# A change to a kernel

A Trainium2 kernel in raw Bass. Each change is traced through the code before it is run; then its result is given, and at the end why.

## The inputs

From the reference program:

~~~python
D_MODEL = 1024
BATCH = 1
SEQ = 512
DEPTH = 2
CHUNK = 64
HEAD_DIM = 64
GROUP_WIDTH = D_MODEL // 4
N_HEADS = GROUP_WIDTH // HEAD_DIM
ROPE_THETA = 10000.0
NEG_INF = -1e30
A_PREV_CHUNKS = 8
REL_CLIP = 128
MLA_NOPE_DIM = HEAD_DIM
MLA_ROPE_DIM = HEAD_DIM // 2
MLA_V_DIM = HEAD_DIM
MLA_Q_RANK = 192
MLA_KV_RANK = 128
Q_BLOCK = 128
SWA_WINDOW = 128
SWA_PREV_CHUNKS = SWA_WINDOW // CHUNK
SWA_KV_HEADS = 2
MEM_LEN = 256
MEM_HEADS = 4
SPLIT_WIDTHS = (
    GROUP_WIDTH, GROUP_WIDTH, GROUP_WIDTH, GROUP_WIDTH,
    MLA_Q_RANK, MLA_KV_RANK, MLA_ROPE_DIM, GROUP_WIDTH,
    GROUP_WIDTH, SWA_KV_HEADS * HEAD_DIM, SWA_KV_HEADS * HEAD_DIM, GROUP_WIDTH,
    GROUP_WIDTH, GROUP_WIDTH,
)
PROJ_WIDTH = sum(SPLIT_WIDTHS)
MIX_WIDTH = D_MODEL
FOURIER_WIDTH = MIX_WIDTH // 2
N_HEADS_2 = (MIX_WIDTH - FOURIER_WIDTH) // HEAD_DIM
N_KV_HEADS = 2
KV_GROUP = N_HEADS_2 // N_KV_HEADS
WINDOW = 128
BLOCK = 128
D_FF = 2816
CONV_WIDTH = 3
EPS = 1e-6
def setup_inputs(seed=0):
    out = dict(first_inputs(seed))
    for name, value in second_inputs(seed + 1).items():
        if name != "x":
            out[name + "_2"] = value
    return out
def setup_inputs(seed=0):
    import zlib
    import numpy as np
    out = dict(_drawn_inputs(seed))
    spreads = {}
    factors = {'rel_bias': 5.623,
     'mla_q_norm': 8.0,
     'w_uq': 2.736,
     'mla_kv_norm': 8.0,
     'swa_sinks': 8.0,
     'norm1_2': 3.302,
     'b_fourier_2': 3.193,
     'q_norm_2': 7.105,
     'k_norm_2': 7.786,
     'sink_2': 8.0,
     'g_fourier_out_2': 6.106,
     'g_attn_out_2': 5.27,
     'norm2_2': 5.481,
     'conv_b_2': 5.363}
    for name, (base, spread) in spreads.items():
        noise = np.random.default_rng([zlib.crc32(name.encode()), seed]).standard_normal(out[name].shape)
        drawn = base * np.exp(spread * noise) if base else spread * noise
        out[name] = __import__('jax').numpy.asarray(drawn.astype(out[name].dtype))
    for name, factor in factors.items():
        out[name] = (out[name] * factor).astype(out[name].dtype)
    return out
~~~

## The kernel

This version passes the check below. Parts that the changes do not touch are left out, as marked.

~~~python
from contextlib import ExitStack
import numpy as np
import concourse.bass as bass
from concourse import mybir
ALU = mybir.AluOpType
ACT = mybir.ActivationFunctionType
AX = mybir.AxisListType
F32 = mybir.dt.float32
F32R = mybir.dt.float32r
I32 = mybir.dt.int32
P = 128
DEPTH = 2
TOK = 512
DM = 1024
KD = DM // P
TT = TOK // P
HD = 64
MEM = 256
FT = 22
HALVES = ((0, 12), (12, 10))
# ... lines 21 to 26 stand in the diff
NEG = -1e30
RING = 4
# ... lines 29 to 35 stand in the diff
    return 2 * k if l == 0 and k < 2 else l * B1_CHUNKS + 2 + k
def b2_chunk(l, k):
# ... lines 38 to 51 stand in the diff
                segs.append((c, early, UP_WIDTH, "up", l * FT, True, PIECES))
            segs.append((c + early, nf - early, UP_WIDTH, "up", l * FT + f0 + early, True, 1))
            segs.append((c + nf, KD, nf * P, f"down{n}", l * KD, True, 1))
# ... lines 55 to 58 left out
AHEAD = 12
CHUNK_CQ, CHUNK_CV, CHUNK_U, CHUNK_CG, CHUNK_BG = 8, 9, 10, 11, 12
# ... lines 61 to 73 stand in the diff
        units += [[], [], [], [("w", l, t)]]
    units += [[("lat_ms", l)]] + [[], [], [], [("w", l, "cq0")]]
    units += [[("lat_q", l), ("lat_kv", l)], [("rot", l, "ck"), ("rot", l, "kr")]] + [[], [], [], [("w", l, "cq1")]]
# ... lines 77 to 87 left out
def ring_plan():
    plan, uses, at = {}, [0] * 8, [0]
    def take(*names, banks=range(RING)):
        for name in names:
            b = banks[at[0] % len(banks)]
            plan[name] = (len(plan), b, uses[b])
            uses[b] += 1
            at[0] += 1
# ... lines 96 to 144 left out
    cols, at = {}, 0
    def add(name, n):
        nonlocal at
        cols[name] = (at, n)
# ... lines 149 to 179 left out
def build(nc, dram, out):
# ... lines 181 to 183 left out
    with ctx:
        base = -(-nc.sbuf_base // 64) * 64
        at = [base]
        def place(name, shape, dt, offset=None):
            size = int(np.prod(shape[1:])) * 4
            where = at[0] if offset is None else offset
            if offset is None:
                at[0] += -(-size // 32) * 32
            return nc.alloc_sbuf_tensor_at(name, shape, dt, offset=where)
        w_hi = place("w_hi", [P, 2, SLOT], F32R)
        w_stage = place("w_stage", [P, 2, SLOT], F32)
        w_lo = place("w_lo", [P, 2, SLOT], F32R)
# ... lines 196 to 199 left out
        probs = place("probs", [P, 3, TOK], F32)
# ... lines 201 to 222 left out
        rtok = place("rtok", [P, 8], F32)
        one_row = place("one_row", [P, 2], F32)
        union = at[0]
        km = place("km", [P, 2, MEM], F32, union)
        vm = place("vm", [P, 2, MEM], F32, union + 2048)
        o1 = [union + 4096]
        def place1(name, shape, dt=F32):
            t = place(name, shape, dt, o1[0])
            o1[0] += int(np.prod(shape[1:])) * 4
            return t
# ... lines 233 to 241 left out
        lat_h = place("lat_h", [P, 3, TOK], F32R, union + 4096)
        lat_l = place("lat_l", [P, 3, TOK], F32R, union + 4096 + 3 * TOK * 4)
        o1[0] = union
# ... lines 245 to 264 stand in the diff
        banks = [ctx.enter_context(nc.psum_tensor(f"ring{i}", [P, 512], F32)) for i in range(RING)]
        s_bank = [ctx.enter_context(nc.psum_tensor(f"scores{i}", [P, 512], F32)) for i in range(2)]
        o_bank = [ctx.enter_context(nc.psum_tensor(f"outs{i}", [P, 512], F32)) for i in range(2)]
        banks += s_bank + o_bank
        sems = {}
        def S(name):
            if name not in sems:
                sems[name] = ctx.enter_context(nc.semaphore(name))
            return sems[name]
        class Chain:
            def __init__(self, eng, name):
                self.eng, self.sem, self.n, self.i, self.per = eng, S(name), 0, None, 0
            def step(self, ins):
                self.n += 1
                ins.then_inc(self.sem, 1)
                self.eng.wait_ge(self.sem, self.n if self.i is None else self.i * self.per + self.n)
# ... lines 281 to 286 left out
        def bank(name):
            return banks[ring[name][1]]
        def wait_full(eng, name, i=None, per=0):
            v = ring[name][0] + 1
            eng.wait_ge(S("ring_full"), v if i is None else i * per + v)
        def freed(name):
            return S(f"ring_freed{ring[name][1]}")
        def wait_taken(eng, name, i=None, per=0):
            v = ring[name][2] + 1
            eng.wait_ge(freed(name), v if i is None else i * per + v)
# ... lines 297 to 300 left out
        def q_of(it):
            b, t, lo = it["branch"], it["pair"], 64 * it["par"]
            cols = slice(it["qt"] * P, it["qt"] * P + P)
# ... lines 304 to 306 left out
        def k_of(it, l):
            b, t, lo, cols = it["branch"], it["pair"], 64 * it["par"], slice(it["k0"] * P, (it["k0"] + it["nb"]) * P)
# ... lines 309 to 342 left out
        def _(sp):
# ... lines 344 to 361 left out
        def _(pool):
            pool.wait_ge(S("one_row_set"), 1)
            def split(slot, chunk, row, use, width, kind, reuse, by_act, pieces):
                if not by_act:
                    pool.wait_ge(S(f"w_landed{slot}"), use(0) * 16 + 16)
                    if reuse:
                        pool.wait_ge(S("w_used"), chunk(-1))
                    for n in range(pieces):
                        cols = slice(n * width // pieces, (n + 1) * width // pieces)
                        ins = nc.gpsimd.tensor_tensor(w_hi[:, slot, cols], w_stage[:, slot, cols],
                                                      one_row[:, 0:1].to_broadcast([P, width // pieces]), ALU.mult)
# ... lines 373 to 384 stand in the diff
        def _(pe):
            used = [False]
            def begin_chunk(c):
                pe.wait_ge(S("w_split"), c + 1)
                used[0] = not isinstance(c, int) or c >= 1
            def mm(o, lhs, rhs, start, stop, last=False):
                ins = nc.tensor.matmul(o, lhs, rhs, start=start, stop=stop, skip_group_check=True)
                if last:
                    ins.then_inc(S("ring_full"), 1)
                elif used[0]:
                    ins.then_inc(S("w_used"), 1)
                    used[0] = False
                return ins
            def r3(o, lh, ll, rh, rl, start, stop, last=False):
                mm(o, ll, rh, start, False)
                mm(o, lh, rl, False, False)
                mm(o, lh, rh, False, stop, last)
            def acquire(name, i=None, per=0):
                v = ring[name][2]
                if v > 0:
                    pe.wait_ge(freed(name), v if i is None else i * per + v)
                return bank(name)
# ... lines 407 to 585 left out
            def u_tile(l, c, t, ch, halves=False):
                o = acquire(("u", l, t, ch))
                for k in range(KD):
                    if halves and k == KD // 2:
                        yield
                    r3(o[:, 0:256], xh[:, k, t * P:t * P + P], xl[:, k, t * P:t * P + P],
# ... lines 592 to 639 stand in the diff
                if t == 0:
                    begin_chunk(c)
# ... lines 642 to 651 left out
            for l in range(DEPTH):
# ... lines 653 to 661 left out
                c0 = b1_chunk(l, 2) - 2
                with pe.Fori(0, AHEAD // 4 - 1) as i:
                    for s in range(2, 4):
                        begin_chunk(i * 2 + (c0 + s))
                        for t in range(2):
                            proj(("w", l, W_IN_TILES[2 * s + t]), (c0 + s) % 2, t, i, 1)
                pe.wait_ge(S("const_loaded"), 16 * 7)
# ... lines 669 to 675 stand in the diff
                        for t in range(2):
                            o = acquire(("wout", l, 2 * s + t), i, 1)
                            for n, k in enumerate(OUT_ORDER):
# ... lines 679 to 696 left out
            for l in range(DEPTH):
                c0 = b2_chunk(l, 0)
# ... lines 699 to 714 left out
                for j in range(TT):
                    ins = nc.tensor.transpose(o[:, j * P:j * P + P], tmp[:, 3, j * P:j * P + P], ident[:, :])
# ... lines 717 to 719 left out
                for t in range(5):
                    x = head_sq(t)
                    for j in range(TT):
                        ins = nc.tensor.matmul(o[:, 8 * t + 2 * j:8 * t + 2 * j + 2], x[:, j * P:j * P + P], head_ones[:, :],
# ... lines 724 to 735 left out
                pe.wait_ge(S("head_inv"), l + 1)
                o = acquire(("k_bc", l))
                for j in range(TT):
                    for h in range(2):
                        ins = nc.tensor.matmul(o[h * HD:h * HD + HD, j * P:j * P + P], head_inv[:, 4, j, h:h + 1].to_broadcast([P, HD]),
                                               ident[:, :], start=True, stop=True, skip_group_check=True)
                ins.then_inc(S("ring_full"), 1)
                attention(PAIRS[DEPTH + l], l, 2, fourier(l, c0))
                mean(("mix_ms", l), 0, y_squares[0:1], after("y_sum", 3 * l + 2), last=False)
                mean(("mix_ms", l), 4, ya_squares[0:1], after("ya_sum", 3 * l + 2), first=False)
# ... lines 746 to 752 stand in the diff
                        for t in range(2):
                            name = ("wo", l, 2 * s + t)
                            o = acquire(name, i, 1)
                            for k in range(KD):
                                if s + t == 0:
                                    pe.wait_ge(S("mix_split"), KD * (DEPTH + l) + k + 1)
                                r3(o[:, :], wtile(w_hi, (c + s) % 2, k, t), wtile(w_lo, (c + s) % 2, k, t), mix_h[:, k, :], mix_l[:, k, :],
                                   k == 0, k == KD - 1, k == KD - 1)
                c = c0 + 13
                for h, (f0, nf) in enumerate(HALVES):
                    first = 0
                    if h == 0:
                        first = 2
                        begin_chunk(c)
# ... lines 767 to 794 left out
        def _(act):
# ... lines 796 to 798 left out
                act.dma_start(dst, src).then_inc(S(name), 16)
            for k in range(0, KD, 2):
# ... lines 801 to 813 stand in the diff
                act.wait_ge(S(f"x_loaded{k // 2}"), 16)
                A(xh[:, k, :], xt[:, k, :], ACT.Copy).then_inc(S("x_hi"), 1)
                if k == 1:
                    act.wait_ge(S("w_landed0"), 16)
                    A(w_hi[:, 0, 0:HALF_SLOT], w_stage[:, 0, 0:HALF_SLOT], ACT.Copy).then_inc(S("first_hi"), 1)
                if k == 3:
                    A(w_hi[:, 0, HALF_SLOT:SLOT], w_stage[:, 0, HALF_SLOT:SLOT], ACT.Copy).then_inc(S("w_hi_done"), 1)
            round_chunk(1)
            def split_memory(l):
                act.wait_ge(S("mem_loaded"), 16 * (l + 1))
                for k in range(KD):
                    A(mem_h[:, k, :], mem_f[:, k, :], ACT.Copy).then_inc(S("mem_hi"), 1)
            split_memory(0)
            def take_memory(l, half, t):
                name = (("mk", "mv")[half], l, t)
                wait_full(act, name)
                A((km, vm)[half][:, t, :], bank(name)[:, 0:MEM], ACT.Copy).then_inc(freed(name), 1)
# ... lines 831 to 835 left out
            def attention(pairs, l, block, take_sums, after_out, between):
                N = len(pairs)
                for t in range(N + 4):
# ... lines 839 to 841 left out
                    if t < N:
                        for it in pairs[t]:
# ... lines 844 to 847 left out
                            A(probs[:, n % 3, 0:w], s_bank[it["par"]][:, 0:w], ACT.Exp, bias=per_row(neg_max, it),
                              scale=1.0 if it["branch"] == "M" else -1.0, accum_out=per_row(row_sum, it)).then_inc(S("exp_done"), 1)
# ... lines 850 to 867 left out
            for l in range(DEPTH):
# ... lines 869 to 1017 left out
                else:
                    for k in range(KD):
                        A(g[:, k, :], xt[:, k, :], ACT.Square).then_inc(S("norm_sq"), 1)
            for l in range(DEPTH):
                def norm_std(name, n=4, scale=1.0):
                    wait_full(act, name)
                    A(stat[:, 0:n], bank(name)[:, 0:n], ACT.Sqrt, bias=V("eps6"), scale=scale).then_inc(freed(name), 1)
                norm_std(("ms", 2 * l))
                for t in range(5):
                    name = ("q", l, t) if t < 4 else ("k", l)
                    wait_full(act, name)
                    A(head_sq(t), bank(name)[:, :], ACT.Square).then_inc(S("head_sq"), 1)
                    if t in (1, 3):
                        round_chunk(b2_chunk(l, 2 + t // 2))
                name = ("tv2", l)
                wait_full(act, name)
                A(v2[:, :, :], bank(name)[:, :].rearrange("p (j c) -> p j c", j=TT), ACT.Copy).then_inc(freed(name), 1)
# ... lines 1035 to 1084 stand in the diff
                    A(ya_squares[k], g[:, 4 + k, :], ACT.Square).then_inc(S("ya_sq"), 1)
                def take_sums(it):
                    evac(("bc", it["o"]), g[:, 4 + it["tile"], :])
                attention(PAIRS[DEPTH + l], l, 2, take_sums, square_pair, fourier())
                norm_std(("mix_ms", l), 8, 2.0)
# ... lines 1090 to 1096 stand in the diff
                    A(xh[:, k, :], xt[:, k, :], ACT.Copy, scale=V((gain, gl), k)).then_inc(S("x_hi"), 1)
# ... lines 1098 to 1112 stand in the diff
                            f = FT * l + f0 + first + s
                            taps = i * 2 + (f0 + first + s)
                            for v, kind in enumerate(("gate", "val")):
                                act.wait_ge(S("normed"), i * 4 + (2 * f + v + 1))
                                A(g[:, 4 * s + 2 + v, :], bank((kind, l, f0 + first + s))[:, :], ACT.Identity, bias=convw[:, l, taps, 4 * v + 3:4 * v + 4],
                                  scale=convw[:, l, taps, 4 * v + 1:4 * v + 2]).then_inc(S("tap_done"), 1)
# ... lines 1119 to 1123 left out
                            A(act_h[:, i * 2 + (first + s), :], o_bank[s][:, :], ACT.Copy).then_inc(S("act_hi"), 1)
# ... lines 1125 to 1153 left out
        def _(dve):
# ... lines 1155 to 1412 left out
            for l in range(DEPTH):
# ... lines 1414 to 1420 left out
                def sum_squares(name, squares, k):
                    dve.wait_ge(S(f"{name}_sq"), 4 * l + k + 1)
                    if k >= 2:
                        dve.wait_ge(S(f"{name}_sum"), 3 * l + k - 1)
                    v.tensor_tensor(squares[0], squares[0], squares[k], ALU.add).then_inc(S(f"{name}_sum"), 1)
# ... lines 1426 to 1442 left out
                v.tensor_tensor(tmp[:, 3, :], bank(name)[:, :], tmp[:, 0, :], ALU.mult).then_inc(freed(name), 1)
# ... lines 1444 to 1447 left out
                v.tensor_tensor(head_inv[:, :, :, :], bank(name)[:, 0:40].rearrange("p (t j h) -> p t j h", t=5, j=TT), inv2,
                                ALU.mult).then_inc(freed(name), 1)
                wait_taken(dve, name)
                dve.sem_inc(S("head_ms"), 1)
                for t in range(5):
# ... lines 1453 to 1457 left out
                    if t == 2:
                        dve.wait_ge(S("head_std"), l + 1)
                        step(v.reciprocal(head_inv[:, :, :, :], head_inv[:, :, :, :]))
                        v.tensor_scalar(head_inv[:, 0:4, :, :], head_inv[:, 0:4, :, :], -1.0, None, ALU.mult).then_inc(S("head_inv"), 1)
                dve.wait_ge(S("rope2_done"), 5 * l + 5)
# ... lines 1463 to 1515 stand in the diff
                        wait_taken(dve, ("bc", it["o"]))
                        dve.wait_ge(S("pv_done"), it["n"] + 1)
                        v.tensor_tensor(g[:, 4 + k, :], o_bank[it["o"] % 2][:, :], g[:, 4 + k, :], ALU.mult).then_inc(S("out_taken"), 1)
# ... lines 1519 to 1522 left out
                v.reciprocal(rtok[:, :], stat[:, :]).then_inc(S("mix_inv"), 1)
# ... lines 1524 to 1528 left out
                dve.sem_inc(freed(("yf_bc", l)), 1)
                dve.sem_inc(freed(("ya_bc", l)), 1)
                mix_lo(KD - 2)
                mix_lo(KD - 1)
                def add_residual(name, k):
                    wait_full(dve, name)
                    v.tensor_tensor(xt[:, k, :], xt[:, k, :], bank(name)[:, :], ALU.add).then_inc(freed(name), 1)
# ... lines 1536 to 1584 left out
def tiles_of(w):
    return np.ascontiguousarray(w.reshape(w.shape[0] // P, P, w.shape[1]).transpose(1, 0, 2))
def padded(a):
    a = a.reshape(P, -1)
    return np.concatenate([a, np.zeros((P, SLOT - a.shape[1]), np.float32)], 1)
def head_cols(heads, first=0):
    return np.concatenate([np.arange(first + h * HD, first + h * HD + HD) for h in heads])
def layouts(i):
# ... lines 1593 to 1595 left out
    mixed = []
    mem_kv = lambda l, half: padded(tiles_of(x["w_mem_kv"][l][:, half * 256:half * 256 + 256]))
    c_order = [0, 2, 1, 3]
    for l in range(DEPTH):
        w = x["w_in"][l]
        cols = {}
        for name, first in (("aq", 0), ("ak", 256), ("av", 512), ("ag", 768), ("bg", 1376), ("mq", 2400), ("mg", 2656)):
            for t in range(2):
                cols[f"{name}{t}"] = w[:, first + t * P:first + t * P + P]
        for name, first in (("cq", 1632), ("cg", 2144)):
# ... lines 1606 to 1623 left out
        rows = np.concatenate([np.arange(512), head_cols(c_order, 512), np.arange(768, 1024)])
# ... lines 1625 to 1627 left out
    w_order = [0, 4, 1, 5, 2, 6, 3, 7]
    s = np.arange(TOK)
# ... lines 1630 to 1636 stand in the diff
        for k in range(2):
# ... lines 1638 to 1646 stand in the diff
    f["mixed"] = np.stack(mixed)
    up = x["w_up_2"].reshape(DEPTH, KD, P, 2, FT, P)
# ... lines 1649 to 1678 left out
    cols, n = vector_columns()
# ... lines 1680 to 1695 left out
        put(("bf", l), by_tile(x["b_fourier_2"][l]))
# ... lines 1697 to 1717 left out
~~~

## The check

Each version is built for the chip and then run in the instruction-level simulator with its race detector on. The run must end, and the outputs must be finite and agree with the reference within bounds. A version can fail by a data race, a semaphore race, a deadlock, NaN or inf, wrong values, a read of memory that it has not written, or a refusal by the build. The simulator fills memory that was never written with NaN and refuses most reads of bytes that still belong to an earlier tile.

## Change 1, to the kernel above

~~~diff
--- before.py
+++ after.py
@@ -21,6 +21,9 @@
 BIAS_ROW = 640
 SEQF = 258
 SLOT = 2 * 2 * 516
+FOLDED = 256
+SIN_COLS, EDGE_ROW = 2 * SEQF, 2 * SEQF + 2 * FOLDED
+FOLD_COLS = 2 * TOK
 UP_WIDTH = 2 * KD * P
 HALF_SLOT = KD * P
 ALPHA = (2.0 * DEPTH) ** 0.25
@@ -29,7 +32,7 @@
 PIECES = 8
 SCALE_B = float((HD + HD // 2) ** -0.5)
 B1_CHUNKS = 19
-B2_FIRST, B2_CHUNKS = DEPTH * B1_CHUNKS, 13 + 12 + 8 + 10 + 8
+B2_FIRST, B2_CHUNKS = DEPTH * B1_CHUNKS, 12 + 12 + 8 + 10 + 8
 def mem_chunk(l, half):
     return 2 * half + 1 if l == 0 else l * B1_CHUNKS + half
 def b1_chunk(l, k):
@@ -38,14 +41,17 @@
     return B2_FIRST + l * B2_CHUNKS + k
 def segments():
     marks = [(0, True, 1), (b1_chunk(0, AHEAD // 2), True, PIECES), (b1_chunk(1, 0), True, 1),
-             (b1_chunk(1, AHEAD // 2), True, PIECES), (b2_chunk(0, 0), False, PIECES), (b2_chunk(0, 2), True, PIECES), (b2_chunk(0, 13), None, 0)]
+             (b1_chunk(1, AHEAD // 2), True, PIECES), (b2_chunk(0, 0), False, PIECES), (b2_chunk(0, 2), True, PIECES),
+             (b2_chunk(0, 7), "fold", PIECES), (b2_chunk(0, 8), True, PIECES), (b2_chunk(0, 12), None, 0)]
     segs = [(c, end - c, SLOT, "mixed", c, by_act, pieces) for (c, by_act, pieces), (end, _, _) in zip(marks, marks[1:])]
     for l in range(DEPTH):
         if l:
-            row = b2_chunk(0, 13) + 13 * (l - 1)
+            row = b2_chunk(0, 12) + 12 * (l - 1)
             segs.append((b2_chunk(l, 0), 2, SLOT, "mixed", row, True, 1))
-            segs.append((b2_chunk(l, 2), 11, SLOT, "mixed", row + 2, True, PIECES))
-        c = b2_chunk(l, 13)
+            segs.append((b2_chunk(l, 2), 5, SLOT, "mixed", row + 2, True, PIECES))
+            segs.append((b2_chunk(l, 7), 1, SLOT, "mixed", row + 7, "fold", PIECES))
+            segs.append((b2_chunk(l, 8), 4, SLOT, "mixed", row + 8, True, PIECES))
+        c = b2_chunk(l, 12)
         for n, (f0, nf) in enumerate(HALVES):
             early = 2 if n == 0 else 0
             if early:
@@ -61,13 +67,13 @@
 OUT_ORDER = [0, 1, 6, 7, 4, 5, 2, 3]
 def fourier_units(l):
     units = []
-    for c in range(2):
-        for t in range(TT):
-            if (c, t) >= (0, 2):
-                units += [[], [("u", l, t, c)]] if c == 0 else [[("u", l, t, c)]]
-    units += [[("A", l, f, c)] for f in range(4) for c in range(2)]
-    units += [[("Pj", l, j)] for j in range(4)] + [[("Qj", l, j)] for j in range(4)]
-    return units + [[], []] + [[("y", l, o)] for o in range(4)]
+    for n in range(2, 2 * TT):
+        units += [[], [("u", l, n % TT, n // TT)]]
+    units += [[], [("A", l, 1, 0)]] + [[("A", l, cs, i)] for cs, i in ((0, 0), (1, 1), (0, 1))]
+    units += [[("pq", l, n)] for n in range(5)]
+    for o in range(4):
+        units += [[("yP", l, o)], [("yQ", l, o)]]
+    return units
 def b1_units(l):
     units = []
     for t in ("bkv", "bq0", "bq1", "ck"):
@@ -245,20 +251,21 @@
         mix_h = place("mix_h", [P, KD, TOK], F32R, union)
         mix_l = place("mix_l", [P, KD, TOK], F32R, union + 16384)
         u_h, u_l = place1("u_h", [P, TT, TOK], F32R), place1("u_l", [P, TT, TOK], F32R)
-        a_h, a_l = place1("a_h", [P, 4, 2 * SEQF], F32R), place1("a_l", [P, 4, 2 * SEQF], F32R)
-        f_h = place("f_h", [P, 4, TOK], F32R, union)
-        f_l = place("f_l", [P, 4, TOK], F32R, union + 4 * TOK * 4)
+        a_h, a_l = place1("a_h", [P, 4, SEQF], F32R), place1("a_l", [P, 4, SEQF], F32R)
+        pq_h = place("pq_h", [P, 5, SEQF], F32R, union)
+        pq_l = place("pq_l", [P, 5, SEQF], F32R, union + 5 * SEQF * 4 + 24)
+        y_sq = place("y_sq", [P, 4, TOK], F32, union + 4 * TT * TOK * 2)
         act_h = place("act_h", [P, 12, TOK], F32R, union)
         act_l = place("act_l", [P, 12, TOK], F32R, union + 12 * TOK * 4)
         q2, k2, v2 = place1("q2", [P, 4, TOK]), place1("k2", [P, TOK]), place1("v2", [P, TT, P])
-        pj = place1("pj", [P, 4, SEQF])
-        sq = place1("sq", [P, 2, TOK])
-        head_inv = place("head_inv", [P, 5, TT, 2], F32, o1[0])
-        pj_sq = place("pj_sq", [P, 2, TOK], F32, o1[0] - (4 * SEQF + 2 * TOK) * 4)
-        y_squares = [sq[:, 0, :], sq[:, 1, :], pj_sq[:, 0, :], pj_sq[:, 1, :]]
+        eo = place1("eo", [P, 2, 3, P])
+        w_fold = place1("w_fold", [P, 2 * FOLD_COLS])
+        head_inv = place1("head_inv", [P, 5, TT, 2])
+        yp = place1("yp", [P, 2, SEQF])
+        y_squares = [y_sq[:, k, :] for k in range(4)]
         ya_squares = [tmp[:, 1, :], tmp[:, 2, :], tmp[:, 3, :], probs[:, 0, :]]
         def head_sq(t):
-            return (probs[:, 0, :], probs[:, 1, :], probs[:, 2, :], sq[:, 0, :], sq[:, 1, :])[t]
+            return (probs[:, 0, :], probs[:, 1, :], probs[:, 2, :], w_fold[:, 0:TOK], w_fold[:, TOK:2 * TOK])[t]
         def V(name, k=0, n=1, rows=slice(0, P)):
             c0 = vec_cols[name][0] + k
             return vec[rows, c0:c0 + n]
@@ -373,12 +380,23 @@
                     ins.then_inc(S("w_hi_done"), 1)
                 if not reuse and slot == 0:
                     return
+                source = w_stage[:, slot, :]
+                if by_act == "fold":
+                    source, width = w_fold, 2 * FOLD_COLS
+                    pool.wait_ge(S(f"w_landed{slot}"), use(0) * 16 + 16)
+                    for n in range(pieces):
+                        first = n % (pieces // 2) * 2 * FOLD_COLS // pieces
+                        cols = slice(first, first + 2 * FOLD_COLS // pieces)
+                        mirrored = slice(FOLD_COLS + first, FOLD_COLS + first + 2 * FOLD_COLS // pieces)
+                        ins = nc.gpsimd.tensor_tensor(w_fold[:, mirrored if 2 * n >= pieces else cols], w_stage[:, slot, cols],
+                                                      w_stage[:, slot, mirrored], ALU.subtract if 2 * n >= pieces else ALU.add)
+                    ins.then_inc(S("w_folded"), 1)
                 pool.wait_ge(S("w_hi_done"), chunk(1))
                 if not reuse:
                     pool.wait_ge(S("w_split"), 1)
                 for n in range(pieces):
                     cols = slice(n * width // pieces, (n + 1) * width // pieces)
-                    ins = nc.gpsimd.tensor_tensor(w_lo[:, slot, cols], w_stage[:, slot, cols], w_hi[:, slot, cols].bitcast(F32), ALU.subtract)
+                    ins = nc.gpsimd.tensor_tensor(w_lo[:, slot, cols], source[:, cols], w_hi[:, slot, cols].bitcast(F32), ALU.subtract)
                 ins.then_inc(S("w_split"), 1)
             stream_loop(pool, split)
         @block.tensor
@@ -592,48 +610,69 @@
                        w_hi[:, c % 2, k * 256:k * 256 + 256], w_lo[:, c % 2, k * 256:k * 256 + 256],
                        k == 0, k == KD - 1, k == KD - 1)
             def fourier(l, c0):
-                for ch in range(2):
-                    if ch == 1:
+                for n in range(2, 2 * TT):
+                    if n == TT:
                         begin_chunk(c0 + 4)
-                    for t in range(TT):
-                        if (ch, t) >= (0, 2):
-                            yield from u_tile(l, c0 + 3 + ch, t, ch, halves=ch == 0)
-                            yield
+                    yield from u_tile(l, c0 + 3 + n // TT, n % TT, n // TT, halves=True)
+                    yield
                 c = c0 + 5
                 begin_chunk(c)
+                def table(arr, t, cs):
+                    return arr[:, c % 2, t * 2 * SEQF + cs * SEQF:t * 2 * SEQF + cs * SEQF + SEQF]
+                def sequence_transform(cs, i, last=True):
+                    pe.wait_ge(S("u_split"), 2 * TT * l + TT * (i + 1))
+                    o = acquire(("A", l, cs, i))
+                    f = slice(FOLDED * cs + i * P, FOLDED * cs + i * P + P)
+                    for t in range(TT):
+                        r3(o[:, 0:SEQF], u_h[:, t, f], u_l[:, t, f], table(w_hi, t, cs), table(w_lo, t, cs),
+                           t == 0, t == TT - 1, last and t == TT - 1)
+                    return o
+                o = sequence_transform(1, 0, last=False)
+                yield
+                f = slice(FOLDED, FOLDED + 1)
                 for t in range(TT):
-                    wait_taken(pe, ("u", l, t, 1))
-                for f in range(4):
-                    for cs in range(2):
-                        o = acquire(("A", l, f, cs))
-                        for t in range(TT):
-                            w = slice(t * 2 * SEQF + cs * SEQF, t * 2 * SEQF + cs * SEQF + SEQF)
-                            r3(o[:, 0:SEQF], u_h[:, t, f * P:f * P + P], u_l[:, t, f * P:f * P + P], w_hi[:, c % 2, w], w_lo[:, c % 2, w],
-                               t == 0, t == TT - 1, t == TT - 1)
-                        yield
-                for f in (2, 3):
-                    for cs in range(2):
-                        wait_taken(pe, ("A", l, f, cs))
-                for cs in range(2):
-                    c = c0 + 6 + cs
-                    begin_chunk(c)
-                    for j in range(4):
-                        o = acquire((("Pj", "Qj")[cs], l, j))
-                        for f in range(4):
-                            w = slice(f * TOK + j * P, f * TOK + j * P + P)
-                            r3(o[:, 0:SEQF], w_hi[:, c % 2, w], w_lo[:, c % 2, w], a_h[:, f, cs * SEQF:cs * SEQF + SEQF],
-                               a_l[:, f, cs * SEQF:cs * SEQF + SEQF], f == 0, f == 3, f == 3)
-                        yield
+                    r3(o[0:1, 0:SEQF], u_h[:, t, f], u_l[:, t, f], table(w_hi, t, 0), table(w_lo, t, 0), t == 0, t == TT - 1, t == TT - 1)
                 yield
-                yield
-                c = c0 + 8
+                for cs, i in ((0, 0), (1, 1), (0, 1)):
+                    sequence_transform(cs, i)
+                    yield
+                c = c0 + 6
                 begin_chunk(c)
-                pe.wait_ge(S("f_split"), 4 * (l + 1))
+                for i in range(2):
+                    wait_taken(pe, ("A", l, 1, i))
+                for i in range(2):
+                    o = acquire(("pq", l, i))
+                    for k in range(2):
+                        w = slice(SIN_COLS + k * FOLDED + i * P, SIN_COLS + k * FOLDED + i * P + P)
+                        r3(o[:, 0:SEQF], w_hi[:, c % 2, w], w_lo[:, c % 2, w], a_h[:, 2 + k, :], a_l[:, 2 + k, :], k == 0, k == 1, k == 1)
+                    yield
+                for i in range(2):
+                    wait_taken(pe, ("A", l, 0, i))
+                for i in range(3):
+                    m = P if i < 2 else 1
+                    o = acquire(("pq", l, 2 + i))
+                    for k in range(2):
+                        w = slice(k * SEQF + i * P, k * SEQF + i * P + m)
+                        r3(o[0:m, 0:SEQF], w_hi[:, c % 2, w], w_lo[:, c % 2, w], a_h[:, k, :], a_l[:, k, :], k == 0, False)
+                    w = slice(EDGE_ROW + i * P, EDGE_ROW + i * P + m)
+                    r3(o[0:m, 0:SEQF], w_hi[0:1, c % 2, w], w_lo[0:1, c % 2, w], a_h[0:1, 2, :], a_l[0:1, 2, :], False, True, True)
+                    yield
+                c = c0 + 7
+                begin_chunk(c)
+                for n in range(5):
+                    wait_taken(pe, ("pq", l, n))
                 for ot in range(4):
-                    o = acquire(("y", l, ot))
-                    for j in range(4):
-                        w = slice(j * TOK + ot * P, j * TOK + ot * P + P)
-                        r3(o[:, :], w_hi[:, c % 2, w], w_lo[:, c % 2, w], f_h[:, j, :], f_l[:, j, :], j == 0, j == 3, j == 3)
+                    o = acquire(("yP", l, ot))
+                    for k in range(2):
+                        w = slice(k * TOK + ot * P, k * TOK + ot * P + P)
+                        r3(o[:, 0:SEQF], w_hi[:, c % 2, w], w_lo[:, c % 2, w], pq_h[:, 2 + k, :], pq_l[:, 2 + k, :], k == 0, False)
+                    w = slice(FOLD_COLS + ot * P, FOLD_COLS + ot * P + P)
+                    r3(o[:, 0:SEQF], w_hi[0:1, c % 2, w], w_lo[0:1, c % 2, w], pq_h[0:1, 4, :], pq_l[0:1, 4, :], False, True, True)
+                    yield
+                    o = acquire(("yQ", l, ot))
+                    for k in range(2):
+                        w = slice(FOLD_COLS + k * TOK + ot * P, FOLD_COLS + k * TOK + ot * P + P)
+                        r3(o[:, 0:SEQF], w_hi[:, c % 2, w], w_lo[:, c % 2, w], pq_h[:, k, :], pq_l[:, k, :], k == 0, k == 1, k == 1)
                     yield
             def memory(l, half, t):
                 c = mem_chunk(l, half)
@@ -669,7 +708,7 @@
                 for t in range(2):
                     transpose_all(("tv", l, f"av{t}"), ("w", l, f"av{t}"), qb[:, t, :])
                 attention(PAIRS[l], l, 1, later_projections(l, c0))
-                c = c0 + 13
+                c = c0 + 12
                 with pe.Fori(0, 2) as i:
                     for s in range(2):
                         begin_chunk(i * 2 + (c + s))
@@ -746,7 +785,7 @@
                 pe.wait_ge(S("mix_inv"), l + 1)
                 spread(("yf_bc", l), rtok, 0)
                 spread(("ya_bc", l), rtok, 4)
-                c = c0 + 9
+                c = c0 + 8
                 with pe.Fori(0, 2) as i:
                     for s in range(2):
                         begin_chunk(i * 2 + (c + s))
@@ -801,13 +840,17 @@
                 load(xt[:, k:k + 2, :], dram["x"][:, k:k + 2, :], f"x_loaded{k // 2}")
             def load_bias(l):
                 load(bias_r[:, :, :], bass.AP(dram["relb"].tensor, l * 4 * BIAS_ROW + 1, [[1, P], [BIAS_ROW, 4], [1, TOK]]), "bias_loaded")
-            def round_chunk(c, width=SLOT, half=None):
+            def round_chunk(c, width=SLOT, half=None, folded=None):
                 first, last = (0, width) if half is None else (half * width // 2, (half + 1) * width // 2)
+                source = w_stage[:, c % 2, :] if folded is None else w_fold
                 if half != 1:
-                    act.wait_ge(S(f"w_landed{c % 2}"), c // 2 * 16 + 16)
+                    if folded is None:
+                        act.wait_ge(S(f"w_landed{c % 2}"), c // 2 * 16 + 16)
+                    else:
+                        act.wait_ge(S("w_folded"), folded + 1)
                     if c >= 2:
                         act.wait_ge(S("w_used"), c - 1)
-                ins = A(w_hi[:, c % 2, first:last], w_stage[:, c % 2, first:last], ACT.Copy)
+                ins = A(w_hi[:, c % 2, first:last], source[:, first:last], ACT.Copy)
                 if half != 0:
                     ins.then_inc(S("w_hi_done"), 1)
             for k in range(KD):
@@ -1035,50 +1078,61 @@
                 act.wait_ge(S("head_ms"), l + 1)
                 chain.step(A(head_inv[:, 0:4, :, :], head_inv[:, 0:4, :, :], ACT.Sqrt, bias=V("eps6x64"), scale=64.0))
                 A(head_inv[:, 4, :, :], head_inv[:, 4, :, :], ACT.Sqrt, bias=V("eps6")).then_inc(S("head_std"), 1)
-                def u_hi(t, ch):
-                    name = ("u", l, t, ch)
+                def u_side(n):
+                    name = ("u", l, n % TT, n // TT)
                     wait_full(act, name)
-                    A(u_h[:, t, ch * 256:ch * 256 + 256], bank(name)[:, 0:256], ACT.Copy, scale=rtok[:, t:t + 1]).then_inc(S("u_hi"), 1)
-                for t in range(2):
-                    u_hi(t, 0)
+                    A(eo[:, n % 2, 0, :], bank(name)[:, P:2 * P], ACT.Copy, scale=rtok[:, n % TT:n % TT + 1]).then_inc(S("u_side"), 1)
+                def parts(tile, n):
+                    return tile[:, n % TT, :].rearrange("p (s c) -> p s c", s=2)[:, :, n // TT * P:n // TT * P + P]
+                def u_hi(n):
+                    wait_taken(act, ("u", l, n % TT, n // TT))
+                    A(parts(u_h, n), eo[:, n % 2, 1:3, :], ACT.Copy).then_inc(S("u_hi"), 1)
+                for n in range(2):
+                    u_side(n)
                 round_chunk(b2_chunk(l, 4))
                 def fourier():
-                    for ch in range(2):
-                        for t in range(TT):
-                            if (ch, t) >= (0, 2):
-                                if ch == 0:
-                                    yield
-                                u_hi(t, ch)
-                                if t == 3:
-                                    round_chunk(b2_chunk(l, 5 + ch))
-                                yield
-                    for f in range(4):
-                        for cs in range(2):
-                            name = ("A", l, f, cs)
-                            wait_full(act, name)
-                            A(a_h[:, f, cs * SEQF:cs * SEQF + SEQF], bank(name)[:, 0:SEQF], ACT.Copy).then_inc(S("a_hi"), 1)
-                            yield
-                    round_chunk(b2_chunk(l, 7))
-                    for j in range(4):
-                        name = ("Pj", l, j)
+                    for n in range(2, 2 * TT):
+                        if n == 2:
+                            u_hi(0)
+                        if n in (4, 5):
+                            round_chunk(b2_chunk(l, 5), half=n - 4)
+                        yield
+                        u_hi(n - 1)
+                        u_side(n)
+                        if n == 2 * TT - 1:
+                            u_hi(n)
+                        yield
+                    round_chunk(b2_chunk(l, 6))
+                    yield
+                    for cs, i in ((1, 0), (0, 0), (1, 1), (0, 1)):
+                        name = ("A", l, cs, i)
                         wait_full(act, name)
-                        A(pj[:, j, :], bank(name)[:, 0:SEQF], ACT.Copy).then_inc(freed(name), 1)
-                        yield
-                    round_chunk(b2_chunk(l, 8))
-                    for j in range(4):
-                        act.wait_ge(S("f_ready"), 4 * l + j + 1)
-                        A(f_h[:, j, :], sq[:, j % 2, :], ACT.Copy).then_inc(S("f_hi"), 1)
-                        yield
-                    round_chunk(b2_chunk(l, 9))
-                    yield
-                    yield
+                        A(a_h[:, 2 * cs + i, :], bank(name)[:, 0:SEQF], ACT.Copy).then_inc(S("a_hi"), 1)
+                        yield
+                    for n in range(5):
+                        name, rows = ("pq", l, n), slice(0, P if n < 4 else 1)
+                        wait_full(act, name)
+                        A(pq_h[rows, n, :], bank(name)[rows, 0:SEQF], ACT.Copy).then_inc(S("pq_hi"), 1)
+                        if n < 2:
+                            round_chunk(b2_chunk(l, 7), 2 * FOLD_COLS, half=n, folded=l)
+                        yield
+                    def square(ot):
+                        wait_taken(act, ("yQ", l, ot))
+                        A(y_squares[ot], g[:, ot, :], ACT.Square).then_inc(S("y_sq"), 1)
                     for ot in range(4):
-                        name = ("y", l, ot)
+                        name = ("yP", l, ot)
                         wait_full(act, name)
-                        A(g[:, ot, :], bank(name)[:, :], ACT.Identity, bias=V(("bf", l), ot)).then_inc(freed(name), 1)
-                        wait_taken(act, name)
-                        A(y_squares[ot], g[:, ot, :], ACT.Square).then_inc(S("y_sq"), 1)
-                        yield
+                        A(yp[:, ot % 2, :], bank(name)[:, 0:SEQF], ACT.Identity, bias=V(("bf", l), ot)).then_inc(freed(name), 1)
+                        if ot == 0:
+                            round_chunk(b2_chunk(l, 8), half=0)
+                        yield
+                        if ot == 0:
+                            round_chunk(b2_chunk(l, 8), half=1)
+                        else:
+                            square(ot - 1)
+                        yield
+                    square(3)
+                    yield
                 def square_pair(it):
                     k = it["tile"]
                     act.wait_ge(S("out_taken"), it["o"] + 1)
@@ -1090,7 +1144,7 @@
                 for k in range(KD):
                     act.wait_ge(S("mix_normed"), KD * l + k + 1)
                     A(mix_h[:, k, :], g[:, k, :], ACT.Copy).then_inc(S("mix_hi"), 1)
-                round_chunk(b2_chunk(l, 10))
+                round_chunk(b2_chunk(l, 9))
                 def prepare_norm(names, gain, gl, k):
                     wait_taken(act, names(k))
                     A(g[:, k, :], xt[:, k, :], ACT.Square).then_inc(S("norm_sq"), 1)
@@ -1098,15 +1152,15 @@
                 for k in range(KD):
                     prepare_norm(lambda k: ("wo", l, k), "g2", l, k)
                     if k in (1, 3, 5):
-                        round_chunk(b2_chunk(l, 11 + k // 2), SLOT if k < 5 else UP_WIDTH)
+                        round_chunk(b2_chunk(l, 10 + k // 2), SLOT if k < 5 else UP_WIDTH)
+                round_chunk(b2_chunk(l, 13), UP_WIDTH)
+                norm_std(("ms", 2 * l + 1))
                 round_chunk(b2_chunk(l, 14), UP_WIDTH)
-                norm_std(("ms", 2 * l + 1))
-                round_chunk(b2_chunk(l, 15), UP_WIDTH)
                 def round_weights(i, c, width):
                     act.wait_ge(S(f"w_landed{c % 2}"), i * 16 + (c // 2 * 16 + 16))
                     act.wait_ge(S("w_used"), i * 2 + (c - 1))
                     A(w_hi[:, c % 2, 0:width], w_stage[:, c % 2, 0:width], ACT.Copy).then_inc(S("w_hi_done"), 1)
-                c0 = b2_chunk(l, 13)
+                c0 = b2_chunk(l, 12)
                 for h, (f0, nf) in enumerate(HALVES):
                     def glu(i, first, width):
                         for s in range(2):
@@ -1463,53 +1517,56 @@
                 name = ("k_bc", l)
                 wait_full(dve, name)
                 v.tensor_tensor(k2[:, :], k2[:, :], bank(name)[:, :], ALU.mult).then_inc(freed(name), 1)
-                def u_lo(t, ch):
-                    name = ("u", l, t, ch)
-                    cols = slice(ch * 256, ch * 256 + 256)
-                    dve.wait_ge(S("u_hi"), 8 * l + 4 * ch + t + 1)
-                    v.scalar_tensor_tensor(out=u_l[:, t, cols], in0=bank(name)[:, 0:256], scalar=rtok[:, t:t + 1],
-                                           in1=u_h[:, t, cols].bitcast(F32), op0=ALU.mult, op1=ALU.subtract).then_inc(freed(name), 1)
-                for t in range(2):
-                    u_lo(t, 0)
+                def u_fold(n):
+                    name, t = ("u", l, n % TT, n // TT), n % TT
+                    dve.wait_ge(S("u_side"), 2 * TT * l + n + 1)
+                    for part, op in ((1, ALU.add), (2, ALU.subtract)):
+                        ins = v.scalar_tensor_tensor(out=eo[:, n % 2, part, :], in0=bank(name)[:, 0:P], scalar=rtok[:, t:t + 1],
+                                                     in1=eo[:, n % 2, 0, :], op0=ALU.mult, op1=op)
+                    ins.then_inc(freed(name), 1)
+                def parts(tile, n):
+                    return tile[:, n % TT, :].rearrange("p (s c) -> p s c", s=2)[:, :, n // TT * P:n // TT * P + P]
+                def u_lo(n):
+                    dve.wait_ge(S("u_hi"), 2 * TT * l + n + 1)
+                    v.tensor_tensor(parts(u_l, n), eo[:, n % 2, 1:3, :], parts(u_h, n).bitcast(F32), ALU.subtract).then_inc(S("u_split"), 1)
+                for n in range(2):
+                    u_fold(n)
                 def fourier():
-                    for ch in range(2):
-                        for t in range(TT):
-                            if (ch, t) >= (0, 2):
-                                if ch == 0:
-                                    yield
-                                u_lo(t, ch)
-                                yield
-                    for f in range(4):
-                        for cs in range(2):
-                            name = ("A", l, f, cs)
-                            cols = slice(cs * SEQF, cs * SEQF + SEQF)
-                            dve.wait_ge(S("a_hi"), 8 * l + 2 * f + cs + 1)
-                            v.tensor_tensor(a_l[:, f, cols], bank(name)[:, 0:SEQF], a_h[:, f, cols].bitcast(F32), ALU.subtract).then_inc(freed(name), 1)
-                            yield
-                    for j in range(4):
-                        yield
-                    for j in range(4):
-                        name = ("Qj", l, j)
-                        wait_taken(dve, ("Pj", l, j))
+                    for n in range(2, 2 * TT):
+                        if n == 2:
+                            u_lo(0)
+                        yield
+                        u_lo(n - 1)
+                        dve.wait_ge(S("u_split"), 2 * TT * l + n - 1)
+                        u_fold(n)
+                        if n == 2 * TT - 1:
+                            u_lo(n)
+                        yield
+                    yield
+                    for k, (cs, i) in enumerate(((1, 0), (0, 0), (1, 1), (0, 1))):
+                        name = ("A", l, cs, i)
+                        dve.wait_ge(S("a_hi"), 4 * l + k + 1)
+                        v.tensor_tensor(a_l[:, 2 * cs + i, :], bank(name)[:, 0:SEQF], a_h[:, 2 * cs + i, :].bitcast(F32),
+                                        ALU.subtract).then_inc(freed(name), 1)
+                        yield
+                    for n in range(5):
+                        name, rows = ("pq", l, n), slice(0, P if n < 4 else 1)
+                        dve.wait_ge(S("pq_hi"), 5 * l + n + 1)
+                        v.tensor_tensor(pq_l[rows, n, :], bank(name)[rows, 0:SEQF], pq_h[rows, n, :].bitcast(F32),
+                                        ALU.subtract).then_inc(freed(name), 1)
+                        yield
+                    for ot in range(4):
+                        yield
+                        name = ("yQ", l, ot)
+                        wait_taken(dve, ("yP", l, ot))
                         wait_full(dve, name)
-                        ft = sq[:, j % 2, :]
-                        v.tensor_tensor(ft[:, 0:257], pj[:, j, 0:257], bank(name)[:, 0:257], ALU.subtract)
-                        v.tensor_tensor(ft[:, 257:512], pj[:, j, 255:0:-1], bank(name)[:, 255:0:-1], ALU.add).then_inc(freed(name), 1)
-                        wait_taken(dve, name)
-                        dve.sem_inc(S("f_ready"), 1)
-                        if j >= 1:
-                            f_lo(j - 1)
-                        yield
-                    f_lo(3)
-                    for _ in range(4):
-                        yield
-                    for k in range(1, 4):
-                        sum_squares("y", y_squares, k)
-                        yield
-                def f_lo(j):
-                    dve.wait_ge(S("f_hi"), 4 * l + j + 1)
-                    v.tensor_tensor(f_l[:, j, :], sq[:, j % 2, :], f_h[:, j, :].bitcast(F32), ALU.subtract).then_inc(S("f_split"), 1)
-                    dve.wait_ge(S("f_split"), 4 * l + j + 1)
+                        v.tensor_tensor(g[:, ot, 0:257], yp[:, ot % 2, 0:257], bank(name)[:, 0:257], ALU.subtract)
+                        v.tensor_tensor(g[:, ot, 257:512], yp[:, ot % 2, 255:0:-1], bank(name)[:, 255:0:-1], ALU.add).then_inc(freed(name), 1)
+                        if ot >= 2:
+                            sum_squares("y", y_squares, ot - 1)
+                        yield
+                    sum_squares("y", y_squares, 3)
+                    yield
                 def take_pair(it, part):
                     k = it["tile"]
                     if part == 0:
@@ -1630,7 +1687,17 @@
     th = 2 * np.pi * ((s[:, None] * s[None, :]) % TOK) / TOK
     cosm, sinm = np.cos(th), np.sin(th)
     seq = np.concatenate([cosm[:, :SEQF], sinm[:, :SEQF]], 1).astype(np.float32)
-    cd, sd = (cosm / TOK).astype(np.float32), (sinm / TOK).astype(np.float32)
+    mirror = (TOK - np.arange(FOLDED)) % TOK
+    mirror[0] = FOLDED
+    def halved(t, axis):
+        a, b = np.take(t, [0], axis), np.take(t, [FOLDED], axis)
+        middle = np.take(t, np.arange(1, FOLDED), axis)
+        return np.concatenate([(a + b) / 2, middle, (a - b) / 2], axis)
+    cos_t = halved(halved(cosm[:FOLDED + 1, :FOLDED + 1] / TOK, 0), 1)
+    by_rows = lambda t: tiles_of(np.pad(t, ((0, 0), (0, t.shape[1] % 2)))).reshape(P, -1)
+    edge = np.zeros((P, SEQF))
+    edge[0, :FOLDED + 1] = cos_t[FOLDED]
+    channel = np.concatenate([by_rows(cos_t[:FOLDED]), by_rows(sinm[:FOLDED, :FOLDED] / TOK), edge], 1).astype(np.float32)
     for l in range(DEPTH):
         w = x["w_in_2"][l]
         q = w[:, head_cols(w_order, 512)]
@@ -1638,9 +1705,10 @@
             mixed.append(padded(tiles_of(q[:, k * 256:k * 256 + 256])))
         mixed.append(padded(tiles_of(w[:, 1024:1280])))
         for k in range(2):
-            mixed.append(padded(tiles_of(w[:, k * 256:k * 256 + 256])))
-        for m in (seq, cd, sd, x["w_fourier_2"][l]):
-            mixed.append(padded(tiles_of(m)))
+            mixed.append(padded(tiles_of(w[:, np.concatenate([np.arange(k * P, k * P + P), mirror[k * P:k * P + P]])])))
+        wf = x["w_fourier_2"][l]
+        for m in (tiles_of(seq), channel, tiles_of(np.concatenate([wf[:FOLDED], wf[mirror]], 0))):
+            mixed.append(padded(m))
         wo = x["w_o_2"][l][np.concatenate([np.arange(512), head_cols(w_order, 512)])]
         for k in range(4):
             mixed.append(padded(tiles_of(wo[:, k * 256:k * 256 + 256])))
~~~

### Trace

1. Hunks in order.
- Constants: `FOLDED`, `SIN_COLS`, `EDGE_ROW`, `FOLD_COLS`; `B2_CHUNKS` goes from 51 to 50. `B1_CHUNKS` stays 19.
- `segments()`: block-2 "mixed" rows go from 13 to 12 per layer, one of them "fold"; up chunks start at `b2_chunk(l, 12)`.
- `fourier_units`: new units u, A, pq, yP, yQ for the PSUM ring.
- Buffers: `a_h/a_l`, `pq_h/pq_l`, `y_sq`, `eo`, `w_fold`, `yp`, and `head_sq`.
- Pool split: a fold stage into `w_fold`, semaphore `w_folded`.
- PE `fourier`: new matmuls.
- PE `-669`: `c = c0 + 13` becomes `c = c0 + 12`.
- PE `-746`: `c = c0 + 9` becomes `c = c0 + 8`.
- ACT: `round_chunk(folded=)`, new `fourier`, chunk numbers 10 to 9, 11 to 10, 14 to 13, 15 to 14, loop base 13 to 12.
- DVE: `u_fold`, `u_lo`, new `fourier`.
- Host: `channel`, mirrored `w_in` columns, `wf[mirror]`.

2. Block-2 chunk count. The host appends q (2), kv (1), u (2), three matrices, and wo (4), which is 12. That matches `b2_chunk(l, 12)` as the up base and 12+12+8+10+8 = 50. The channel table is 516 + 512 + 258 = 1286 columns, with `SIN_COLS` = 516 and `EDGE_ROW` = 1028; it fits `SLOT` = 2064. This closes.

3. Pool fold. With `pieces` = 8, each piece is 256 wide: n = 0 gives columns 0:256 and mirrored 1024:1280; n = 3 gives 768:1024; n = 4..7 write the mirrored 1024:2048 by subtraction. All 2048 columns of `w_fold` are written before `ins.then_inc(S("w_folded"), 1)`. Here a core serves the same partitions in each instruction, so the Trainium skill's warning about partitions written by a different Q7 core does not apply; what orders the later `w_lo` read after the fold is Pool's wait on `w_hi_done`, which ACT raises for this chunk behind its own wait on `w_folded`. ACT waits `w_folded` at `folded + 1`, which is 1 for l = 0. This closes.

4. u side. For n = 2, ACT runs `u_hi(1)` and then `u_side(2)` into `eo[:, 0, 0, :]`. Is `eo` slot 0 still read by `u_fold(0)`? ACT's `u_hi(0)` has already waited `wait_taken(("u", l, 0, 0))`, which the second fold instruction raises. DVE waits `u_split` at 2·4·l + n − 1 = 1 before `u_fold(2)` writes parts 1 and 2; `u_lo(0)` raised it to 1, after its wait on `u_hi` ≥ 1. This closes.

5. pq and overlays. `pq_h` starts at `union`, over `u_h`. The first ACT write follows a full pq bank, so PE has finished every A matmul that reads u, since matmuls complete in program order. `y_sq` spans union+16384 to +24576, over `a_h/a_l`; `square(0)` follows yQ, behind all pq matmuls. This closes.

6. Matmuls at one row. `o[0:1, 0:SEQF]` with start=True clears the bits of quadrant 0 in that bank, but the first group there is already complete and is overwritten on row 0 as intended. Operands `a_h[0:1, 2, :]` and `w_hi[0:1, ...]` both start at partition 0. This closes.

7. The PE hunk at `-669`. Its context is `attention(PAIRS[l], l, 1, later_projections(l, c0))` followed by `o = acquire(("wout", ...))`: this is block 1. Here `c0 = b1_chunk(l, 2) - 2`. For l = 0, `b1_chunk(0, 2)` = 0·19 + 2 + 2 = 4, so c0 = 2. Block 1 of layer 0 covers chunks up to 20 − 2 = 18, because `mem_chunk(1, 0)` = 19. Four wout chunks end at 18, so they are 15, 16, 17, 18, which is c0 + 13. Did block 1 lose a chunk? No: `B1_CHUNKS` is unchanged, no block-1 host line is changed, and `CHUNK_BG` = 12 makes chunk c0 + 12 = 14 the bg weights. With the new line wout uses chunks 14 to 17.

8. Following that loop with numbers. The wout matmul's operand slices are left out; the matching wo loop uses `(c + s) % 2`. With c = 14, s = 0 reads slot 0 and s = 1 reads slot 1; before, s = 0 read slot 1, where chunk 15 stands. `begin_chunk(14)` waits `w_split` ≥ 15, met long before. Chunks 1 to 14 have been begun, so `w_used` is 14. The first non-last matmul of the wout group raises it to 15.

9. Who waits for 15? `act.wait_ge(S("w_used"), c - 1)` for c = 16, whose slot is 0. `segments()` gives chunks from `b1_chunk(0, 6)` = 8 to 20 to ACT. So ACT copies chunk 16 into `w_hi[:, 0]` once the first wout matmul is done, and Pool then writes `w_lo[:, 0]`. PE is at that time reading slot 0 for the remaining matmuls of t = 0 and t = 1. The next trip's wait, `begin_chunk(15)`, needs `w_split` ≥ 16, which does not cover chunk 16. Nothing orders the ACT write with the PE reads.

10. Could the left-out ACT lines of block 1 add an order? If they follow the block-2 shape, where rounding of the third output chunk follows the second output tile being taken, then chunk 17 waits for `w_used` ≥ 16. That value comes from the first wout matmul of s = 1, which reads slot 1, the slot chunk 17 overwrites. The same collision returns, because each permission is now issued by a matmul on the slot about to be replaced. Even where an order existed, wout would multiply by bg or a neighbouring chunk's weights, so the values would be wrong.

11. Block 2's own `c = c0 + 13`, before `for h, (f0, nf) in enumerate(HALVES)`, stands unchanged, whereas up now begins at `b2_chunk(l, 12)`. PE is one chunk late there; `begin_chunk(c)` waits for one chunk further than its data, and by the end of layer 1 that reaches a `w_split` count past the last chunk. A hang would follow, but much later than block 1.

12. Weighing. The two edits of the offset landed on the wrong one of two identical lines. First met is layer 0's wout loop: PE reads slot 0 while ACT and Pool overwrite it, with only the first matmul ordered. Wrong values and a later hang come behind it. The detector is on, so a data race on `w_hi`/`w_lo` is the forecast.

Verdict before the run: it fails with a data race (chance of passing: 3 in 100).

### Result

The version failed with a data race.

~~~text
RaceCondition: Single-core race (core 0)
WRITE(w_hi_49) without proper synchronization with prior op READ(w_hi_49) which is PE instruction #1147, but this WRITE is only synchronized with PE instructions through #1145.
Prior Instruction I-2555 :  PE Matmult out=[dt.float32@ring2_set:[[512, 128], [1, 512]]] in=[dt.float32r@xh_53_set:[[4096, 128], [1, 512]], dt.float32r@w_hi_49_set:[[4128, 128], [1, 128]]] start_tensor_calc=False stop_tensor_calc=False tile_size=(128, 128) tile_position=(0, 0) 
Current Instruction I-8356 : ACT Activation wait:S[w_used]>=15 out=[dt.float32r@w_hi_49_set:[[4128, 128], [1, 2064]]] in=[dt.float32@w_stage_50_set:[[4128, 128], [1, 2064]], 0, 1, 0] func=ActivationFunctionType.Copy  update:S[w_hi_done]++1
~~~

## Trying a fix

Steps 7 to 9 found this fault: the shifted line is block 1's. The message's ACT write with `wait:S[w_used]>=15` is chunk 16 into slot 0, and PE #1147 is a wout read ordered only through #1145. Step 11's twin, block 2's `c = c0 + 13`, needs the 12.

~~~diff
--- before.py
+++ after.py
@@ -709,5 +709,5 @@
                     transpose_all(("tv", l, f"av{t}"), ("w", l, f"av{t}"), qb[:, t, :])
                 attention(PAIRS[l], l, 1, later_projections(l, c0))
-                c = c0 + 12
+                c = c0 + 13
                 with pe.Fori(0, 2) as i:
                     for s in range(2):
@@ -798,5 +798,5 @@
                                 r3(o[:, :], wtile(w_hi, (c + s) % 2, k, t), wtile(w_lo, (c + s) % 2, k, t), mix_h[:, k, :], mix_l[:, k, :],
                                    k == 0, k == KD - 1, k == KD - 1)
-                c = c0 + 13
+                c = c0 + 12
                 for h, (f0, nf) in enumerate(HALVES):
                     first = 0
~~~

Block 1 again reads chunks 15 to 18 from their own slots, and block 2's up loop starts at `b2_chunk(l, 12)`, as `segments()` and ACT do. The sequence of `w_used` and `w_split` then matches one count per chunk. No space or count is added. The risk is a second fault in the new Fourier units, ring plan or folded tables, which the early race hid; the checked overlays and waits make a pass likely. Chance of passing: 82 in 100.

The patched version passed the check.

The run confirms both offsets together; neither was tested alone, and the patched version was not run on a chip. The operands of the wout matmul are left out, so that #1147 is a wout read is inferred from the count: the first wout matmul raises `w_used` to 15. Chunks "15 to 18" are layer 0's; in layer 1 the base is 34. The patch cures the fault and gives up nothing: the folded Fourier path stays whole.

## Why change 1 failed

The rule is the code's: the first matmul of chunk c-1 raises `w_used` to c-1, and that releases the slot of chunk c-2 for chunk c. It holds only if each chunk is begun once and in order.

Before the change, chunk 15, in slot 1, gave the release after PE's last read of chunk 14. A chip would be harmed: nothing holds ACT back from weights in use, and wout multiplies the wrong chunk anyway.

The trace in hindsight. Steps 7 to 9 decided it: wout at 14 to 17 against 15 to 18, the doubled use of slot 0, and the wait at 15.

Step 12 is false in "The two edits of the offset landed on the wrong one": one edit did. `c0 + 9` to `c0 + 8` is right, and block 2's `c = c0 + 13` was missed. Step 9 calls `begin_chunk(15)` "The next trip's wait", but it is the `s = 1` pass of the same `pe.Fori` trip; its conclusion is not affected.

Step 10 rests on left-out ACT lines. Step 11 finds a real second slip, which the patched version mends, but it is wrong to put the hang down to a count passed at the end of layer 1. With `c = c0 + 13`, the first `begin_chunk(c)` of layer 0's up loop waits for `w_split` at c0 + 14, so for chunk c0 + 13 to be split. ACT rounds that chunk only once `w_used` is c0 + 12, and the last wo chunk leaves it at c0 + 11. PE would have to start a matmul of the next chunk to raise it, so PE and ACT wait for each other there already. This follows from the printed waits; no run showed it.

To carry over. When a change removes a chunk from one block's weight stream, recompute every base offset in each block against that block's own chunk count. Then check which slot the matmul that raises the release semaphore is reading.
